# A change to a kernel

A Trainium2 kernel in Tile. Each change is traced through the code before it is run; then its result is given, and at the end why.

## The inputs

From the reference program:

~~~python
D_MODEL = 2048
BATCH = 1
SEQ = 256
DEPTH = 1
HEAD_DIM = 128
N_HEADS_A = 8
N_HEADS_B = 8
D_A = N_HEADS_A * HEAD_DIM
D_B = N_HEADS_B * HEAD_DIM
D_MIX = D_A + D_B
IDX_HEADS = 16
IDX_DIM = 64
DSA_TOPK_MAX = 256
MOBA_BLOCK = 256
MOBA_TOPK_MAX = 3
DSA_Q_CHUNK = 64
MOBA_Q_CHUNK = 16
RMS_EPS = 1e-6
NEG_INF = -1e30
COL_WIDTHS = [D_A, D_A, D_A, D_A,
              IDX_HEADS * IDX_DIM, IDX_DIM, IDX_HEADS,
              D_B, D_B, D_B, D_B]
D_IN = sum(COL_WIDTHS)
COL_SPLITS = [int(s) for s in np.cumsum(COL_WIDTHS)[:-1]]
CHUNK = 64
N_META = 16
D_ATTN = D_MODEL // 2
ATTN_HEADS = D_ATTN // HEAD_DIM
POOL_WINDOWS = (2, 4, 8, 16)
N_POOL_GROUPS = len(POOL_WINDOWS)
D_POOL = D_MODEL // 2
POOL_GROUP_DIM = D_POOL // N_POOL_GROUPS
D_FF = 11 * D_MODEL // 4
CONV_WIDTH = 3
Q_BLOCK = 128
EPS = 1e-6
SPLIT_SIZES = (D_ATTN, D_ATTN, D_ATTN, ATTN_HEADS, D_POOL, D_MODEL, D_MODEL)
SPLIT_IDX = tuple(int(i) for i in np.cumsum(SPLIT_SIZES)[:-1])
def setup_inputs(seed=0):
    out = dict(first_inputs(seed))
    for name, value in second_inputs(seed + 1).items():
        if name != "x":
            out[name + "_2"] = value
    return out
def setup_inputs(seed=0):
    import zlib
    import numpy as np
    out = dict(_drawn_inputs(seed))
    spreads = {}
    factors = {'b_ada': 5.698,
     'g_norm': 4.213,
     'q_norm_a': 8.0,
     'k_norm_a': 8.0,
     'k_norm_idx': 5.832,
     'q_norm_b': 8.0,
     'k_norm_b': 8.0,
     'mix_pre_g_2': 3.045,
     'mix_post_g_2': 13.31,
     'ffn_pre_g_2': 9.49,
     'ffn_conv_b_2': 10.053,
     'ffn_post_g_2': 20.787}
    for name, (base, spread) in spreads.items():
        noise = np.random.default_rng([zlib.crc32(name.encode()), seed]).standard_normal(out[name].shape)
        drawn = base * np.exp(spread * noise) if base else spread * noise
        out[name] = __import__('jax').numpy.asarray(drawn.astype(out[name].dtype))
    for name, factor in factors.items():
        out[name] = (out[name] * factor).astype(out[name].dtype)
    return out
~~~

## The kernel

This version passes the check below. Parts that the changes do not touch are left out, as marked.

~~~python
from contextlib import ExitStack
import numpy as np
import concourse.bass as bass
import concourse.bacc as bacc
import concourse.tile as tile
from concourse import mybir
from concourse._compat import with_exitstack
from concourse.bass_utils import run_bass_kernel_spmd
F32 = mybir.dt.float32
F32R = mybir.dt.float32r
BF16 = mybir.dt.bfloat16
AF = mybir.ActivationFunctionType
ALU = mybir.AluOpType
AX = mybir.AxisListType
PSUM = bass.MemoryType.PSUM
RAW, HI, LO, PAIRS = 8, 4, 4, 44
P = 128
D = 2048
KC = D // P
T = 256
NM = 16
TM = T + NM
Q0 = NM - 2
TQ = TM - Q0
H = 8
IH, ID = 16, 64
TOPK = 64
EPS = 1e-6
FF = 11 * D // 4
NFF = FF // P
NHALF = 2
FH = NFF // NHALF
KS = (3, 4, 4, 5)
KGROUPS = tuple((sum(KS[:j]), n) for j, n in enumerate(KS))
BIG = 1e33
NEG = -1e30
GONE = -3e38
SLOPES = [2.0 ** -(i + 1) for i in range(H)]
WINDOWS = (2, 4, 8, 16)
TMB = [("ka", 1024), ("qa", 0), ("va", 2048), ("kb", 6224), ("qb", 5200)]
C_ZA, C_QI, C_KI, C_VB, C_ZB = 3072, 4096, 5120, 7248, 8272
VEC = {}
def _vec_layout():
    at = 0
    for name, n in (("bada", 48), ("gnorm", 16), ("qna", 1), ("kna", 1), ("kni", 1), ("qnb", 1), ("knb", 1),
                    ("pre", 16), ("bq", 8), ("bk", 8), ("bv", 8), ("bf", 1), ("bu", 8), ("bga", 16), ("bgp", 16),
                    ("psc", 8), ("post", 16), ("fpre", 16), ("cw", 3 * 88), ("cb", 88)):
        VEC[name] = (at, n)
        at += n
    return at
NVEC = _vec_layout()
def pack(inp):
# ... lines 53 to 55 left out
    out["xT"] = a["x"][0].T.reshape(KC, P, T).transpose(1, 0, 2)
    out["metaT"] = a["meta_tokens_2"].T.reshape(KC, P, NM).transpose(1, 0, 2)
    wa = a["w_ada"][0].T.reshape(48, P, 2, 1024)
    out["wada"] = wa.transpose(0, 2, 1, 3)
    def fm(w):
        k, n = w.shape
        t = w.reshape(k // 1024, 8, P, n // P, P)
        return t.transpose(3, 0, 2, 1, 4).reshape(n // P, k // 1024, P, 1024)
    def tk(w):
        k, n = w.shape
        return w.reshape(k // P, P, n // 512, 512).transpose(2, 0, 1, 3)
    w = a["w_in"][0]
    out["w1t"] = np.concatenate([tk(w[:, c:c + 1024]) for _, c in TMB])
    out["w1q"] = tk(w[:, C_QI:C_QI + 1024])
    out["w1i"] = w[:, C_KI:C_KI + 80].reshape(2, 8, P, 80).transpose(0, 2, 1, 3).reshape(2, P, 640)
# ... lines 71 to 87 left out
    out["fpost"] = np.broadcast_to(a["ffn_post_g_2"][0].reshape(4, 1, 512), (4, P, 512))
    vec = np.zeros((P, NVEC), f)
    def put(name, v):
        at, n = VEC[name]
        v = np.asarray(v)
        if v.shape[0] % P == 0:
            vec[:, at:at + n] = v.reshape(n, P).T
        else:
            vec[:v.shape[0], at] = v
    put("bada", a["b_ada"][0])
    put("gnorm", a["g_norm"][0])
    put("qna", a["q_norm_a"][0])
    put("kna", a["k_norm_a"][0])
    put("kni", np.concatenate([a["k_norm_idx"][0]] * 2))
    put("qnb", a["q_norm_b"][0])
    put("knb", a["k_norm_b"][0])
    put("pre", a["mix_pre_g_2"][0])
    put("bq", b[:1024])
    put("bk", b[1024:2048])
    put("bv", b[2048:3072])
    put("bf", b[3072:3080])
    put("bu", b[3080:4104])
    put("bga", b[4104:6152])
    put("bgp", b[6152:])
    put("psc", a["pool_scale_2"][0])
    put("post", a["mix_post_g_2"][0])
    put("fpre", a["ffn_pre_g_2"][0])
    put("cw", a["ffn_conv_w_2"][0].reshape(-1))
    put("cb", a["ffn_conv_b_2"][0])
    out["cT"] = a["c"][0].reshape(KC, P).T
    out["vec"] = vec
    return {k: np.ascontiguousarray(v) for k, v in out.items()}
@with_exitstack
def tile_hybrid_layers(ctx: ExitStack, tc: tile.TileContext, i: dict, out: bass.AP, dbg=None):
    nc = tc.nc
    dbg = dbg or (lambda *a: None)
    cp = ctx.enter_context(tc.tile_pool(name="const", bufs=1))
    wp = ctx.enter_context(tc.tile_pool(name="weights", bufs=1))
    up = ctx.enter_context(tc.tile_pool(name="pairs", bufs=PAIRS))
    sp = ctx.enter_context(tc.tile_pool(name="small", bufs=2))
    pm = ctx.enter_context(tc.tile_pool(name="pm", bufs=4, space=PSUM))
    pS = ctx.enter_context(tc.tile_pool(name="ps", bufs=2, space=PSUM))
    pT = ctx.enter_context(tc.tile_pool(name="pt", bufs=2, space=PSUM))
    keep = tc.keep_in_program_order
    def pair(name, shape=(P, 2, TM), dt=F32):
        return up.tile(list(shape), dt, name=name, tag="pair")
    def bank(name, f=2):
        return pair(name, (P, f, 512 // f))
    def tmp(name):
        return sp.tile([P, TM], F32, name=name, tag="tmp", bufs=4)
    def big(name):
        return sp.tile([P, 432], F32, name=name, tag="big", bufs=4)
    def ps_mm():
        return pm.tile([P, 512], F32, name="mm", tag="mm")
    def ps_s():
        return pS.tile([P, 512], F32, name="sc", tag="s")
    def ps_t():
        return pT.tile([P, 512], F32, name="tp", tag="t")
    def wraw(src, n=1024):
        r_ = wp.tile([P, 1024], F32, name="wr", tag="wr", bufs=RAW)
        d = r_[:, :n]
        if len(src.shape) == 3:
            d = d.rearrange("p (a b) -> p a b", a=src.shape[1])
        nc.sync.dma_start(d, src)
        return r_
    def wload(src, n=1024):
        r_ = wraw(src, n)
        h = wp.tile([P, 1024], F32R, name="wh", tag="wh", bufs=HI)
        lo = wp.tile([P, 1024], F32R, name="wl", tag="wl", bufs=LO)
        nc.scalar.copy(h[:, :n], r_[:, :n])
        nc.vector.tensor_tensor(lo[:, :n], r_[:, :n], h[:, :n].bitcast(F32), op=ALU.subtract)
        return h, lo
    def act_pair():
        t = pair("ap", dt=F32R)
        return t[:, 0, :], t[:, 1, :]
    def split(src, n):
        h, lo = act_pair()
        nc.scalar.copy(h[:, :n], src)
        nc.vector.tensor_tensor(lo[:, :n], src, h[:, :n].bitcast(F32), op=ALU.subtract)
        return h, lo
    def split_scaled(src, col, n):
        h, lo = act_pair()
        nc.scalar.activation(h[:, :n], src, AF.Copy, scale=col)
        nc.vector.scalar_tensor_tensor(lo[:, :n], src, col, h[:, :n].bitcast(F32), op0=ALU.mult, op1=ALU.subtract)
        return h, lo
    def mm3(ps, l, r_, start, stop):
        if len(l) == 1 or len(r_) == 1:
            nc.tensor.matmul(ps, l[-1], r_[-1], start=start, stop=stop)
            return
        nc.tensor.matmul(ps, l[0], r_[0], start=start, stop=False)
        nc.tensor.matmul(ps, l[0], r_[1], start=False, stop=False)
        nc.tensor.matmul(ps, l[1], r_[0], start=False, stop=stop)
    def cut(t, s):
        return tuple(x[:, s] for x in t)
    def fm_chunk(tiles, acts, n, first=0, m=P, off=0):
        ps = ps_mm()
        total = sum(t[1] for t in tiles)
        at = 0
        for src, nk in tiles:
            w = wload(src, nk * m)
            for j in range(nk):
                mm3(ps[:m, :n], cut(w, slice(j * m, (j + 1) * m)), cut(acts[first + at], slice(off, off + n)),
                    at == 0, at == total - 1)
                at += 1
        return ps
    def square(src, n):
        q = tmp("sq")[:, :n]
        nc.scalar.activation(q, src, AF.Square)
        return q
    def sumsq_add(ssum, src, n, first):
        if first:
            nc.scalar.activation(ssum[:, :n], src, AF.Square)
        else:
            nc.vector.tensor_tensor(ssum[:, :n], ssum[:, :n], square(src, n), op=ALU.add)
    def hold_clock(src, n):
        ps = ps_mm()
        for _ in range(n):
            nc.tensor.matmul(ps[:, :src.shape[-1]], ones, src, start=True, stop=True)
    def rsqrt_of(parts, count, n, ps=None, warm=0):
        ps = (ps_t() if ps is None else ps)[:, :n]
        for j, q in enumerate(parts):
            nc.tensor.matmul(ps, ones, q[:, :n], start=j == 0, stop=j == count - 1)
        y = sp.tile([P, TM], F32, name="rinv", tag="rinv", bufs=2)[:, :n]
        v_ = tmp("rv")[:, :n]
        t = tmp("rt")[:, :n]
        nc.scalar.activation(t, ps, AF.Ln, bias=eps, scale=1.0 / D)
        nc.scalar.activation(y, t, AF.Exp, scale=-0.5)
        nc.vector.tensor_scalar(v_, ps, 1.0 / D, EPS, op0=ALU.mult, op1=ALU.add)
        if warm:
            hold_clock(v_, warm)
        nc.vector.tensor_tensor(t, y, y, op=ALU.mult)
        nc.vector.scalar_tensor_tensor(t, t, -0.5, v_, op0=ALU.mult, op1=ALU.mult)
        nc.vector.scalar_tensor_tensor(y, t, 1.5, y, op0=ALU.add, op1=ALU.mult)
        return y
    def warm_ln():
        tc.keep_in_program_order(nc.scalar.preload_act_table_set("natural_log_exp_and_others"))
    def ssum_tile():
        return sp.tile([P, TM], F32, name="ss", tag="ss", bufs=2)
    r = cp.tile([P, KC, TM], F32, name="r")
    vec = cp.tile([P, NVEC], F32, name="vec")
    sc = cp.tile([P, 2, KC], F32, name="sc")
    nc.scalar.dma_start(sc[:, 0, :], i["cT"])
    nc.scalar.preload_act_table_set("exp_and_others")
    for j in range(4):
        nc.sync.dma_start(r[:, 4 * j:4 * j + 4, NM:], i["xT"][:, 4 * j:4 * j + 4, :])
    w00 = []
    for c in (0, 16):
        w00 += [wraw(i["wada"][c, hf]) for hf in range(2)]
        if c == 0:
            nc.sync.dma_start(vec, i["vec"])
    def v(name, j=0, n=1):
        at = VEC[name][0] + j
        return vec[:, at:at + n]
    ones = cp.tile([P, P], F32, name="ones")
    nc.vector.memset(ones, 1.0)
    eps = cp.tile([P, 1], F32, name="eps")
    nc.vector.memset(eps, EPS)
    ident = cp.tile([P, P], F32, name="ident")
    nc.gpsimd.memset(ident, 1.0)
    nc.gpsimd.affine_select(ident, ident, pattern=[[-1, P]], compare_op=ALU.is_equal, fill=0.0, base=0, channel_multiplier=1)
    ps = ps_t()
    for _ in range(5):
        nc.tensor.matmul(ps[:, :P], ones, ones, start=True, stop=True)
    nc.scalar.activation(sc[:, 1, :], sc[:, 0, :], AF.Tanh, scale=0.5)
    nc.vector.scalar_tensor_tensor(sc[:, 1, :], sc[:, 1, :], 1.0, sc[:, 0, :], op0=ALU.add, op1=ALU.mult)
    cB = cp.tile([P, 2, 1024], F32, name="cB")
    for j in range(4):
        ps = ps_mm()
        for q in range(4):
            k = 4 * j + q
            nc.tensor.matmul(ps[:, q * P:q * P + P], sc[:, 1, k:k + 1].to_broadcast([P, P]), ident, start=True, stop=True)
        nc.vector.tensor_scalar(cB[:, j // 2, (j % 2) * 512:(j % 2) * 512 + 512], ps, 0.5, None, op0=ALU.mult)
    neghalf = cp.tile([P, 16], F32, name="neghalf")
    nc.gpsimd.memset(neghalf, -0.5)
    HALF = (slice(0, 128), slice(128, 384))
    dist = pair("dist", (P, 384))
    for b, s in enumerate(HALF):
        n = s.stop - s.start
        nc.gpsimd.iota(dist[:, s], pattern=[[-1, n]], base=128 * b, channel_multiplier=1, allow_small_or_imprecise_dtypes=True)
        nc.gpsimd.affine_select(dist[:, s], dist[:, s], pattern=[[-1, n]], compare_op=ALU.is_ge, fill=BIG, base=128 * b, channel_multiplier=1)
    mod = cp.tile([P, 48], F32, name="mod")
    mpart = cp.tile([P, 48, 3], F32, name="mpart")
    qg = cp.tile([P, 2], F32, name="qg")
    nc.gpsimd.tensor_scalar(mpart[:, :, 2], v("bada", 0, 48), 0.0, None, op0=ALU.add)
    nc.gpsimd.tensor_scalar(mpart[:, 16:32, 2], mpart[:, 16:32, 2], 1.0, None, op0=ALU.add)
    nc.vector.tensor_scalar(qg[:, 0:1], v("qna"), P ** -0.5, None, op0=ALU.mult)
    nc.vector.tensor_scalar(qg[:, 1:2], v("qnb"), P ** -0.5, None, op0=ALU.mult)
    junk = [pair("junk", (P, 1024), BF16) for _ in range(2)]
    def ada(col, ws=None):
        for hf in range(2):
            w = ws.pop(0) if ws else wraw(i["wada"][col, hf])
            nc.vector.tensor_tensor_reduce(junk[hf], w, cB[:, hf, :], 1.0, 0.0, op0=ALU.mult, op1=ALU.add,
                                           accum_out=mpart[:, col, hf:hf + 1])
    def mod_sum(c0, n):
        nc.vector.tensor_reduce(mod[:, c0:c0 + n], mpart[:, c0:c0 + n, :], axis=AX.X, op=ALU.add)
    hA = {}
    RINV = [None]
    def make_h(k):
        x = tmp("xh")[:, :T]
        nc.vector.scalar_tensor_tensor(x, r[:, k, NM:], v("gnorm", k), RINV[0], op0=ALU.mult, op1=ALU.mult)
        nc.vector.tensor_reduce(mod[:, k:k + 17:16], mpart[:, k:k + 17:16, :], axis=AX.X, op=ALU.add)
        h, lo = act_pair()
        nc.scalar.activation(h[:, :T], x, AF.Identity, scale=mod[:, 16 + k:17 + k], bias=mod[:, k:k + 1])
        nc.scalar.activation(x, x, AF.Identity, scale=mod[:, 16 + k:17 + k], bias=mod[:, k:k + 1])
        nc.vector.tensor_tensor(lo[:, :T], x, h[:, :T].bitcast(F32), op=ALU.subtract)
        hA[k] = (h, lo)
    NG = len(KGROUPS)
    acc = {}
    def acc_add(key, ps, g):
        if g == 0 or key in resident:
            acc[key] = bank("acc")
            nc.scalar.copy(acc[key].rearrange("p a b -> p (a b)"), ps)
        else:
            d = acc[key].rearrange("p a b -> p (a b)")
            nc.vector.tensor_tensor(d, ps, d, op=ALU.add)
    def k_tiles(src, k0, n):
        k = k0
        while k < k0 + n:
            m = min(2, k0 + n - k)
            yield [(k + j, j * 512) for j in range(m)], w_at(src, k, m)
            k += m
    def w_at(src, k, m):
        return wload(src[k:k + m].rearrange("a p f -> p a f"), m * 512)
    resident = {("ka", b, hf): None for b in range(2) for hf in range(2)}
    def tm_block(g, nm, b, src, k0, n):
        keys = [(nm, b, hf) for hf in range(2)]
        pss = []
        for hf, key in enumerate(keys):
            if key in resident:
                if g == 0:
                    resident[key] = ps_s() if hf == 0 else ps_t()
                pss.append(resident[key])
            else:
                pss.append(ps_mm())
        for ks, w in k_tiles(src, k0, n):
            for k, o in ks:
                for hf in range(2):
                    first = k == (0 if keys[hf] in resident else k0)
                    last = k == (KC if keys[hf] in resident else k0 + n) - 1
                    mm3(pss[hf], cut(hA[k], slice(hf * 128, hf * 128 + 128)), cut(w, slice(o, o + 512)), first, last)
        for hf, key in enumerate(keys):
            if key not in resident or g == NG - 1:
                acc_add(key, pss[hf], g)
    def quad(g, k0, n):
        pss = {}
        tiles = {}
        out = []
        def begin():
            for b in range(4):
                for hf in range(2):
                    key = (TMB[b // 2][0], b % 2, hf)
                    if key in resident:
                        if g == 0:
                            resident[key] = ps_s() if hf == 0 else ps_t()
                        pss[key] = resident[key]
                    else:
                        pss[key] = ps_mm()
        def load(k):
            m = min(2, k0 + n - k)
            for b in range(4):
                w = w_at(i["w1t"][b], k, m)
                for j in range(m):
                    tiles[b, k + j] = w, j * 512
        def step(k):
            if k == k0:
                begin()
            if (k - k0) % 2 == 0 and (0, k) not in tiles:
                load(k)
            for b in range(4):
                w, o = tiles.pop((b, k))
                for hf in range(2):
                    key = (TMB[b // 2][0], b % 2, hf)
                    mm3(pss[key], cut(hA[k], slice(hf * 128, hf * 128 + 128)), cut(w, slice(o, o + 512)),
                        k == (0 if key in resident else k0), k == (KC if key in resident else k0 + n) - 1)
            if k == k0 + n - 1:
                for key, ps in pss.items():
                    if key not in resident or g == NG - 1:
                        acc_add(key, ps, g)
        return [(1.38 * 4, k, lambda k=k: step(k)) for k in range(k0, k0 + n)], load
    def fq_block(g, b, src, k0, n):
        ws = list(k_tiles(src, k0, n))
        for j in range(2):
            ps = ps_mm()
            for f in (2 * j, 2 * j + 1):
                for ks, w in ws:
                    for k, o in ks:
                        mm3(ps[:, (f % 2) * T:(f % 2) * T + T], cut(w, slice(o + f * P, o + f * P + P)), cut(hA[k], slice(0, T)),
                            k == k0, k == k0 + n - 1)
            acc_add(("qi", 2 * b + j), ps, g)
    def ki_block():
        ps = fm_chunk([(i["w1i"][0], 8), (i["w1i"][1], 8)], hA, T, m=ID + IH)
        t = tmp("ki")
        nc.scalar.copy(t[:ID + IH, :T], ps[:ID + IH, :T])
        tp = ps_mm()
        for hf in range(2):
            nc.tensor.transpose(tp[:, hf * 128:hf * 128 + ID + IH], t[:ID + IH, hf * 128:hf * 128 + 128], ident[:ID + IH, :ID + IH])
        return [tp[:, hf * 128:hf * 128 + ID + IH] for hf in range(2)]
    def group_steps(g):
        k0, n = KGROUPS[g]
        st, load = quad(g, k0, n)
        st += [(1.38 * n, k0 + n - 1, lambda b=b: fq_block(g, b, w1q[b], k0, n)) for b in range(2)]
        st += [(1.38 * n, k0 + n - 1, lambda b=b: tm_block(g, TMB[b // 2][0], b % 2, i["w1t"][b], k0, n)) for b in range(4, 10)]
        return st, load
    def ada_steps(k):
        def last():
            ada(16 + k)
            make_h(k)
        return [lambda: ada(k), last]
    def run(steps, ahead, at):
        for cost, k, f in steps:
            while ahead and (ahead[0][0] < at + cost or ahead[0][1] <= k):
                ahead.pop(0)[2]()
            f()
            at += cost
        return at
    w1q = [i["w1q"][b] for b in range(2)]
    warm_ln()
    sqs = []
    for j in range(8):
        q = bank("sq")
        nc.scalar.activation(q, r[:, 2 * j:2 * j + 2, NM:], AF.Square)
        if j >= 4 and j % 2 == 1:
            nc.vector.tensor_tensor(sqs[-1], sqs[-1], q, op=ALU.add)
        else:
            sqs.append(q)
    nsum = [q[:, j, :] for q in sqs for j in range(2)]
    RINV[0] = rsqrt_of(nsum, len(nsum), T)
    for c in (0, 16):
        ada(c, w00)
    make_h(0)
    groups = [group_steps(g) for g in range(NG)]
    groups[0][1](0)
    ahead = []
    t = 0
    for g in range(NG - 1):
        k0, n = KGROUPS[g + 1]
        length = 16.6 * KGROUPS[g][1]
        a = (5.5 * KGROUPS[g][1] if g == 0 else 5.5 * (KGROUPS[g][1] - 1))
        z = length + 5.5 * (n - 1) - 9
        ahead += [(t + a + (z - a) * (j + e / 2) / (n - 0.5), k0 + j, f) for j in range(n) for e, f in enumerate(ada_steps(k0 + j))]
        t += length
    ahead = [(0, k, f) for k in range(1, KS[0]) for f in ada_steps(k)] + ahead
    at = 0
    for g in range(NG - 1):
        at = run(groups[g][0], ahead, at)
        if g == 0:
            keep(nc.sync.dma_start(r[:, :, :NM], i["metaT"]))
    heads = {}
    def head_norm(key, gain):
        nss = sp.tile([P, 16], F32, name="nss", bufs=2)
        nrs = sp.tile([P, 16], F32, name="nrs", bufs=2)
        for blk in range(2):
            for f in range(2):
                a = acc[key, blk, f].rearrange("p a b -> p (a b)")
                for h in range(4):
                    sqt = tmp("sq")
                    at = blk * 8 + f * 4 + h
                    nc.scalar.activation(sqt[:, :P], a[:, h * P:h * P + P], AF.Square, accum_out=nss[:, at:at + 1])
        nc.vector.tensor_scalar(nss, nss, 1.0 / P, EPS, op0=ALU.mult, op1=ALU.add)
        nc.gpsimd.tensor_tensor(nrs, nss, neghalf, op=ALU.pow)
        for blk in range(2):
            av = [acc[key, blk, f].rearrange("p a b -> p (a b)").rearrange("p (h d) -> p h d", h=4) for f in range(2)]
            for f in range(2):
                at = blk * 8 + f * 4
                nc.vector.tensor_tensor(av[f], av[f], nrs[:, at:at + 4, None].to_broadcast([P, 4, P]), op=ALU.mult)
            for pr in range(2):
                t = ps_t()
                for h in range(2):
                    for f in range(2):
                        nc.tensor.transpose(t[:, h * T + f * 128:h * T + f * 128 + 128], av[f][:, 2 * pr + h, :], ident)
                d = bank("hT")
                nc.scalar.activation(d.rearrange("p a b -> p (a b)"), t, AF.Copy, scale=gain)
                heads[key, 4 * blk + 2 * pr] = d[:, 0, :]
                heads[key, 4 * blk + 2 * pr + 1] = d[:, 1, :]
    at = run(groups[NG - 1][0][:KS[-1]], ahead, at)
    steps = [f for _, _, f in groups[NG - 1][0][KS[-1]:]]
    head_norm("ka", v("kna"))
    kiw = ki_block()
    kq = pair("kq", (P, 2, 2, ID))
    wix = sp.tile([P, 2, IH], F32, name="wix", bufs=1)
    kss = sp.tile([P, 2], F32, name="kss", bufs=1)
    krs = sp.tile([P, 2], F32, name="krs", bufs=1)
    for hf in range(2):
        sqt = tmp("sq")
        nc.scalar.activation(sqt[:, :ID], kiw[hf][:, :ID], AF.Square, accum_out=kss[:, hf:hf + 1])
        nc.scalar.activation(wix[:, hf, :], kiw[hf][:, ID:ID + IH], AF.Copy, scale=IH ** -0.5)
    nc.vector.tensor_scalar(kss, kss, 1.0 / ID, EPS, op0=ALU.mult, op1=ALU.add)
    nc.gpsimd.tensor_tensor(krs, kss, neghalf[:, :2], op=ALU.pow)
    for hf in range(2):
        for j in range(2):
            nc.vector.tensor_scalar(kq[:, hf, j, :], kiw[hf][:, :ID], krs[:, hf:hf + 1], None, op0=ALU.mult)
    kiT = pair("kiT", (P, T))
    def ki_transpose():
        tp = ps_t()
        for hf in range(2):
            nc.tensor.transpose(tp[:, hf * 128:hf * 128 + 128], kq[:, hf].rearrange("p a b -> p (a b)"), ident)
        nc.scalar.activation(kiT, tp[:, :T], AF.Copy, scale=v("kni"))
    score = pair("score", (P, 384))
    def index_head(hh):
        b = ID * (hh % 2)
        ch = hh // 2
        qt = acc["qi", ch // 2][b:b + ID, ch % 2, :]
        L = ps_s()
        nc.tensor.matmul(L[:, 0:128], qt[:, 0:128], kiT[b:b + ID, 0:128], start=True, stop=True)
        nc.tensor.matmul(L[:, 128:384], qt[:, 128:256], kiT[b:b + ID, :], start=True, stop=True)
        rl = big("rl")
        nc.scalar.activation(rl[:, :384], L[:, :384], AF.Relu, scale=ID ** -0.5)
        for hf, s in enumerate(HALF):
            w = wix[:, hf, hh:hh + 1]
            if hh == 0:
                nc.vector.tensor_scalar(score[:, s], rl[:, s], w, None, op0=ALU.mult)
            else:
                nc.vector.scalar_tensor_tensor(score[:, s], rl[:, s], w, score[:, s], op0=ALU.mult, op1=ALU.add)
    distm = pair("distm", (P, 384))
    m8 = sp.tile([P, 2, 8], F32, name="m8", bufs=1)
    def topk_start():
        for b, s in enumerate(HALF):
            nc.gpsimd.affine_select(score[:, s], score[:, s], pattern=[[-1, s.stop - s.start]], compare_op=ALU.is_ge, fill=NEG,
                                    base=128 * b, channel_multiplier=1)
    def topk_round():
        for hf, s in enumerate(HALF):
            nc.vector.max(m8[:, hf, :], score[:, s])
            nc.vector.match_replace(score[:, s], m8[:, hf, :], score[:, s], GONE)
    def topk_end():
        nc.vector.tensor_scalar(distm, score, -2e38, BIG, op0=ALU.is_gt, op1=ALU.mult)
        nc.vector.tensor_tensor(distm, distm, dist, op=ALU.add)
    gate_cols = list(range(32, 48))
    def next_gate():
        if gate_cols:
            ada(gate_cols.pop(0))
    for s_ in steps[:2]:
        s_()
# ... lines 520 to 524 left out
        for _ in range(4):
# ... lines 526 to 541 left out
    def silu2(z, src):
        n = src.shape[-1]
        t = bank("th").rearrange("p a b -> p (a b)")[:, :n]
        nc.scalar.activation(t, src, AF.Tanh, scale=0.5)
        nc.vector.scalar_tensor_tensor(z, t, 1.0, src, op0=ALU.add, op1=ALU.mult)
    def z_chunk(zi):
        ps = fm_chunk([(i["w1z"][zi, 0], 8), (i["w1z"][zi, 1], 8)], hA, T)
        if zi % 2 == 0:
            zt[zi // 2] = bank("z")
        silu2(zt[zi // 2][:, zi % 2, :], ps[:, :T])
    yA = {}
    def attn1(hh, qk, kk, vk, bias, at):
        q, k = heads[qk, hh], heads[kk, hh]
        va = [acc[vk, hh // 4, f].rearrange("p a b -> p (a b)")[:, (hh % 4) * P:(hh % 4) * P + P] for f in range(2)]
        S = ps_s()
        nc.tensor.matmul(S[:, 0:128], q[:, 0:128], k[:, 0:128], start=True, stop=True)
        nc.tensor.matmul(S[:, 128:384], q[:, 128:256], k, start=True, stop=True)
        bt = sp.tile([P, 384], F32, name="bt", tag="bt", bufs=2)
        nc.scalar.activation(bt, bias, AF.Copy, scale=-SLOPES[hh])
        ns, p = big("ns"), big("p")
        mx = sp.tile([P, 3], F32, name="mx", tag="mx", bufs=3)
        sm = sp.tile([P, 3], F32, name="sm", tag="sm", bufs=3)
        rs = sp.tile([P, 3], F32, name="rs", tag="rs", bufs=3)
        for hf, s in enumerate(HALF):
            nc.vector.tensor_tensor_reduce(ns[:, s], S[:, s], bt[:, s], -1.0, 3e38,
                                           op0=ALU.add, op1=ALU.min, accum_out=mx[:, hf:hf + 1])
        for hf, s in enumerate(HALF):
            nc.scalar.activation(p[:, s], ns[:, s], AF.Exp, scale=-1.0, bias=mx[:, hf:hf + 1], accum_out=sm[:, hf:hf + 1])
        nc.vector.reciprocal(rs[:, :2], sm[:, :2])
        for hf, s in enumerate(HALF):
            nc.vector.tensor_scalar(p[:, s], p[:, s], rs[:, hf:hf + 1], None, op0=ALU.mult)
        t = ps_t()
        for j in range(3):
            nc.tensor.transpose(t[:, j * 128:j * 128 + 128], p[:, j * 128:j * 128 + 128], ident)
        pt = big("pt")
        nc.scalar.copy(pt[:, :384], t[:, :384])
        y = ps_t()
        nc.tensor.matmul(y[:, 0:128], va[0], pt[:, 0:128], start=True, stop=True)
        nc.tensor.matmul(y[:, 128:256], va[0], pt[:, 128:256], start=True, stop=False)
        nc.tensor.matmul(y[:, 128:256], va[1], pt[:, 256:384], start=False, stop=True)
        z = zt[at // 2][:, at % 2, :]
        nc.vector.scalar_tensor_tensor(z, y[:, :T], 0.5, z, op0=ALU.mult, op1=ALU.mult)
# ... lines 584 to 589 left out
    for b in range(2):
        pss = [ps_mm() for _ in range(2)]
        for a, (ks, w) in enumerate(k_tiles(i["w1v"][b], 0, KC)):
            for k, o in ks:
                for hf in range(2):
                    mm3(pss[hf], cut(hA[k], slice(hf * 128, hf * 128 + 128)), cut(w, slice(o, o + 512)), k == 0, k == KC - 1)
            if a % 2 == 1:
                hh = b * 4 + a // 2
                attn1(hh, "qa", "ka", "va", distm, hh)
            next_gate()
        for hf in range(2):
            acc_add(("vb", b, hf), pss[hf], 0)
    for zi in range(8):
        z_chunk(8 + zi)
# ... lines 604 to 611 left out
    for part in range(2):
        for f in range(KC):
            ps = fm_chunk([(i["wout"][f, part], 8)], yA, T, first=8 * part)
            nc.vector.scalar_tensor_tensor(r[:, f, NM:], ps[:, :T], mod[:, 32 + f:33 + f], r[:, f, NM:],
                                           op0=ALU.mult, op1=ALU.add)
            if part == 0 and f == 0:
                attn1(7, "qb", "kb", "vb", dist, 15)
            if part == 1:
# ... lines 620 to 622 left out
                if f == KC - 2:
                    warm_ln()
    dbg("r1", r)
    rinv = rsqrt_of((ss, square(r[:, KC - 1, :], TM)), 2, TM)
    mask = pair("mask", (P, 432))
    nc.gpsimd.memset(mask, 0.0)
    for s, n, base in ((0, 144, 16), (144, 272, 144), (416, 16, 14)):
        nc.gpsimd.affine_select(mask[:, s:s + n], mask[:, s:s + n], pattern=[[-1, n]], compare_op=ALU.is_ge, fill=NEG,
                                base=base, channel_multiplier=1)
    def proj(ch, n, off):
        ps = fm_chunk([(i["w2"][ch, 0], 8), (i["w2"][ch, 1], 8)], rg, n, off=off)
        t = tmp("pj")
        nc.vector.tensor_tensor(t[:, :n], ps[:, :n], rinv[:, off:off + n], op=ALU.mult)
        return t
    bqs = cp.tile([P, 8], F32, name="bqs")
    nc.vector.tensor_scalar(bqs, v("bq", 0, 8), P ** -0.5, None, op0=ALU.mult)
    fl = [pair("fl", (8, TM)) for j in range(3)]
    def forget():
        psf = fm_chunk([(i["w2f"].rearrange("p k f -> p (k f)"), 16)], rg, TM, m=8)
        nc.vector.tensor_tensor(fl[0], psf[:8, :TM], rinv[:8, :], op=ALU.mult)
        nc.vector.tensor_scalar(fl[0], fl[0], v("bf")[:8], -1.0, op0=ALU.add, op1=ALU.mult)
        nc.vector.scalar_tensor_tensor(fl[1], fl[0], -1.0, fl[0], op0=ALU.mult, op1=ALU.max)
        nc.scalar.activation(fl[2], fl[1], AF.Exp, scale=-1.0)
        nc.scalar.activation(fl[1], fl[2], AF.Ln, bias=1.0)
        nc.vector.scalar_tensor_tensor(fl[2], fl[0], 0.0, fl[1], op0=ALU.max, op1=ALU.add)
        cur, nxt, s = 2, 0, 1
        while s < TM:
            nc.vector.tensor_copy(fl[nxt][:, :s], fl[cur][:, :s])
            nc.vector.tensor_tensor(fl[nxt][:, s:], fl[cur][:, s:], fl[cur][:, :TM - s], op=ALU.add)
            cur, nxt = nxt, (1 if nxt == 0 else 0)
            s *= 2
        n2 = pair("n2", (8, 416))
        nc.vector.tensor_copy(n2[:, :144], fl[cur][:, :144])
        nc.vector.tensor_copy(n2[:, 144:], fl[cur])
        bd = pair("bd", (8, 8, 16))
        nc.vector.tensor_tensor(bd, ident[:8, :8, None].to_broadcast([8, 8, 16]), fl[cur][:, None, :16].to_broadcast([8, 8, 16]), op=ALU.mult)
        ps = ps_s()
        nc.tensor.matmul(ps[:2, :P], ones[:8, :2], bd.rearrange("p a b -> p (a b)"), start=True, stop=True)
        m2 = cp.tile([2, P], F32, name="mask2")
        nc.vector.tensor_tensor(m2.rearrange("p (a b) -> p a b", a=8), ps[:2, :P].rearrange("p (a b) -> p a b", a=8),
                                mask[:2, None, 416:432].to_broadcast([2, 8, 16]), op=ALU.add)
        n2h, n2l = (pair("n2p", (8, 416), F32R) for _ in range(2))
        nc.scalar.copy(n2h, n2)
        nc.vector.tensor_tensor(n2l, n2, n2h.bitcast(F32), op=ALU.subtract)
        return (n2h, n2l), m2
    ao = {}
    def qkv(h):
        qk = pair("qk")
        q, k = qk[:, 0, :], qk[:, 1, :]
        t = proj(h, TQ, Q0)
        nc.scalar.activation(q[:, :TQ], t[:, :TQ], AF.Identity, scale=P ** -0.5, bias=bqs[:, h:h + 1])
        t = proj(8 + h, TM, 0)
        nc.scalar.activation(k, t, AF.Identity, bias=v("bk", h))
        t = proj(16 + h, TM, 0)
        vv = tmp("vv")
        nc.scalar.activation(vv, t, AF.Identity, bias=v("bv", h))
        tp = ps_t()
        nc.tensor.transpose(tp[:, 0:128], vv[:, 16:144], ident)
        nc.tensor.transpose(tp[:, 128:256], vv[:, 144:272], ident)
        nc.tensor.transpose(tp[:16, 256:384], vv[:, 0:16], ident)
        vt = pair("vt", (P, 384))
        nc.scalar.copy(vt[:, :256], tp[:, :256])
        nc.scalar.copy(vt[:16, 256:384], tp[:16, 256:384])
        return q, k, vt
    REGS = ((P, slice(2, 130), slice(0, 144), 144), (P, slice(130, 258), slice(144, 416), 272),
            (2, slice(0, 2), slice(416, 432), 16))
    def attn2(h, q, k, vt):
        S = ps_s()
        sel = one8[:, h:h + 1].to_broadcast([8, P])
        mx = sp.tile([P, 3], F32, name="mx", tag="mx", bufs=3)
        sm = sp.tile([P, 3], F32, name="sm", tag="sm", bufs=3)
        rs = sp.tile([P, 3], F32, name="rs", tag="rs", bufs=3)
        ns, p = big("ns"), big("p")
        nc.tensor.matmul(S[:, :416], sel, ncum2[0], start=True, stop=False)
        nc.tensor.matmul(S[:, :416], sel, ncum2[1], start=False, stop=False)
        nc.tensor.matmul(S[:, 0:144], q[:, 2:130], k[:, :144], start=False, stop=False)
        nc.tensor.matmul(S[:, 144:416], q[:, 130:258], k, start=False, stop=True)
        nc.tensor.matmul(S[:2, 416:432], q[:, 0:2], k[:, :16], start=True, stop=True)
        for j, (m, qs, ks, n) in enumerate(REGS):
            b = mask[:m, ks] if j < 2 else mask2[:, 16 * h:16 * h + 16]
            nc.vector.tensor_tensor_reduce(ns[:m, ks], S[:m, ks], b, -1.0, 3e38,
                                           op0=ALU.add, op1=ALU.min, accum_out=mx[:m, j:j + 1])
        for j, (m, qs, ks, n) in enumerate(REGS):
            nc.scalar.activation(p[:m, ks], ns[:m, ks], AF.Exp, scale=-1.0, bias=mx[:m, j:j + 1], accum_out=sm[:m, j:j + 1])
        nc.vector.reciprocal(rs[:, :2], sm[:, :2])
        nc.vector.reciprocal(rs[:2, 2:3], sm[:2, 2:3])
        for j, (m, qs, ks, n) in enumerate(REGS):
            nc.vector.tensor_scalar(p[:m, ks], p[:m, ks], rs[:m, j:j + 1], None, op0=ALU.mult)
        t1 = ps_t()
        nc.tensor.transpose(t1[:, 0:128], p[:, 16:144], ident)
        nc.tensor.transpose(t1[:, 128:256], p[:, 160:288], ident)
        nc.tensor.transpose(t1[:, 256:384], p[:, 288:416], ident)
        t2 = ps_t()
        nc.tensor.transpose(t2[:16, 0:2], p[:2, 416:432], ident[:2, :2])
        nc.tensor.transpose(t2[:16, 2:130], p[:, 0:16], ident)
# ... lines 718 to 720 left out
        q2 = sp.tile([16, TQ], F32, name="q2", tag="q2", bufs=1)
        nc.scalar.copy(q2, t2[:16, :TQ])
        y = ps_t()
        nc.tensor.matmul(y[:, 0:258], vt[:16, 256:384], q2, start=True, stop=False)
        nc.tensor.matmul(y[:, 2:258], vt[:, 0:128], q1[:, 0:256], start=False, stop=False)
        nc.tensor.matmul(y[:, 130:258], vt[:, 128:256], q1[:, 256:384], start=False, stop=True)
        ao[h] = split(y[:, :TQ], TQ)
    one8 = cp.tile([8, 8], F32R, name="one8")
    nc.scalar.copy(one8, ident[:8, :8])
    ncum2, mask2 = forget()
    prev = None
    for h in range(H):
        cur_h = (h,) + qkv(h)
        if prev is not None:
            attn2(*prev)
        prev = cur_h
    u = {}
    dd = {}
    win = [pair("win", (P, NM + TM)) for j in range(2)]
    for t in win:
        nc.vector.memset(t[:, :NM], 0.0)
    def pool_window(j):
        w = WINDOWS[j // 2]
        uj = tmp("u")
        t = proj(24 + j, TM, 0)
        nc.scalar.activation(uj, t, AF.Identity, bias=v("bu", j))
# ... lines 747 to 760 left out
    def pool_out(hf):
        w = wload(i["wpool"][hf])
        banks = [ps_s(), ps_s(), ps_t(), ps_t()]
        for g in range(2):
            for o in range(2):
                ps = banks[2 * g + o]
                for k in range(2):
                    c = (g * 2 + k) * 256 + o * P
                    mm3(ps[:, :TQ], cut(w, slice(c, c + P)), cut(dd[hf * 4 + g * 2 + k], slice(0, TQ)), k == 0, k == 1)
                j = hf * 4 + g * 2 + o
                po[j] = split_scaled(ps[:, :TQ], v("psc", j), TQ)
# ... lines 772 to 778 left out
    hb = cp.tile([P, 32], F32, name="hb")
    nc.vector.tensor_scalar(hb, v("bga", 0, 32), 0.5, None, op0=ALU.mult)
    def gate_tanh(f, j):
        t = proj(32 + 16 * j + f, TQ, Q0)
        if f % 2 == 0:
            gm[f // 2, j] = pair("gm")
        nc.scalar.activation(gm[f // 2, j][:, f % 2, :TQ], t[:, :TQ], AF.Tanh, scale=0.5, bias=hb[:, 16 * j + f:16 * j + f + 1])
    def gated(f, j, ps):
        g = gm[f // 2, j][:, f % 2, :TQ]
        nc.vector.scalar_tensor_tensor(g, g, 1.0, ps[:, :TQ], op0=ALU.add, op1=ALU.mult)
    def pooled(f):
        gated(f, 1, fm_chunk([(i["wpo"][f, 0], 8)], po, TQ))
# ... lines 791 to 812 left out
        ps = fm_chunk([(i["wo2"][f, 0], 8), (i["wo2"][f, 1], 8)], mx2, TQ)
# ... lines 814 to 822 left out
    rinv = rsqrt_of((ss, last), 2, TQ, warm=3)
    def post(k0, n):
        m, rr = mg[k0 // 2][:, k0 % 2:k0 % 2 + n, :TQ], r[:, k0:k0 + n, Q0:]
        keep(nc.vector.tensor_tensor(m, m, rinv[:, None, :].to_broadcast([P, n, TQ]), op=ALU.mult))
        keep(nc.vector.tensor_tensor(rr, m, rr, op=ALU.add))
    todo = []
    for k0, n in ((0, 1), (1, 1)) + tuple((k, 2) for k in range(2, KC, 2)):
# ... lines 830 to 840 left out
    def up_first():
        pss = [ps_s(), ps_s(), ps_t(), ps_t()]
        for a in range(8):
            w = wload(i["wup0"][a])
            for j in range(2):
                k = 2 * a + j
                for f in range(4):
                    o = j * 512 + f * P
                    mm3(pss[f][:, :TQ], cut(w, slice(o, o + P)), cut(rg[k], slice(0, TQ)), k == 0, k == KC - 1)
        return pss
    pss = up_first()
    ups = {}
    def up_chunk(j, e):
        ch = 2 * (j - 2) + e
        return fm_chunk([(i["wup"][ch, 0], 8), (i["wup"][ch, 1], 8)], rg, TQ)
# ... lines 856 to 859 left out
        last = square(r[:, KC - 1, Q0:], TQ)
# ... lines 861 to 863 left out
    rinv = rsqrt_of((ss, last), 2, TQ, ps_mm())
    gg = {}
    def conv(ps, ch):
        a = tmp("ca")
        nc.vector.tensor_tensor(a[:, :TQ], ps[:, :TQ], rinv, op=ALU.mult)
        o = big("co")[:, :T]
        nc.scalar.activation(o, a[:, 2:TQ], AF.Identity, scale=v("cw", 2 * 88 + ch), bias=v("cb", ch))
        nc.vector.scalar_tensor_tensor(o, a[:, 1:TQ - 1], v("cw", 88 + ch), o, op0=ALU.mult, op1=ALU.add)
        nc.vector.scalar_tensor_tensor(o, a[:, 0:T], v("cw", ch), o, op0=ALU.mult, op1=ALU.add)
        return o
    def pair_out(j, og, ov):
        nc.scalar.activation(og, og, AF.Gelu_apprx_tanh)
        nc.vector.tensor_tensor(og, og, ov, op=ALU.mult)
        gg[j] = split(og, T)
# ... lines 878 to 882 left out
    fss = sp.tile([P, 2, 4], F32, name="fss", bufs=1)
    fms = sp.tile([P, 2], F32, name="fms", bufs=1)
    frs = sp.tile([P, 2], F32, name="frs", bufs=1)
    def order(n):
        if n == 1:
            return [(hf, 0, e) for e in range(2) for hf in range(2)]
        return [(hf, q, e) for hf in range(2) for q in range(n) for e in range(2)]
    def down_end(hf, fb, between=lambda: None):
        o = ffa[hf, fb]
        nc.vector.tensor_tensor(o, pss[hf], o, op=ALU.add)
        sq = flat(bank("sqo"))
        nc.scalar.activation(sq, o, AF.Square, accum_out=fss[:, hf, fb:fb + 1])
        between()
        nc.vector.tensor_tensor(o, o, gain[fb], op=ALU.mult)
    def residual_T(*fbs):
        for fb in fbs:
            for hf in range(2):
                t = ps_t()
                for q in range(4):
                    nc.tensor.transpose(t[:, q * P:q * P + P], r[:, 4 * fb + q, NM + hf * P:NM + hf * P + P], ident)
                rT[hf, fb] = flat(bank("rT"))
                nc.scalar.copy(rT[hf, fb], t)
    def flat(t):
        return t.rearrange("p a b -> p (a b)")
# ... lines 907 to 931 left out
    def finish(hf, fb):
        o = ffa[hf, fb]
        keep(nc.vector.scalar_tensor_tensor(o, o, frs[:, hf:hf + 1], rT[hf, fb], op0=ALU.mult, op1=ALU.add))
        (nc.sync, nc.scalar)[fb % 2].dma_start(out[hf * P:hf * P + P, fb * 512:fb * 512 + 512], o)
    def fnorm(hf):
        m = fms[:, hf:hf + 1]
        keep(nc.vector.tensor_reduce(m, fss[:, hf, :], axis=AX.X, op=ALU.add))
        keep(nc.vector.tensor_scalar(m, m, 1.0 / D, EPS, op0=ALU.mult, op1=ALU.add))
        nc.gpsimd.tensor_tensor(frs[:, hf:hf + 1], m, neghalf[:, :1], op=ALU.pow)
# ... lines 941 to 946 left out
def build(arrays, dbg=None):
    nc = bacc.Bacc("TRN2", target_bir_lowering=False, num_devices=1)
    ins = {k: nc.dram_tensor(f"in_{k}_dram", a.shape, F32, kind="ExternalInput").ap() for k, a in arrays.items()}
    out = nc.dram_tensor("out_0_dram", (T, D), F32, kind="ExternalOutput").ap()
    with tile.TileContext(nc, schedule_with_timeline_sim=True) as tc:
        tile_hybrid_layers(tc, ins, out, dbg=(lambda n, t: dbg(nc, n, t)) if dbg else None)
    return nc
def kernel(**inputs):
    arrays = pack(inputs)
    nc = build(arrays)
    res = run_bass_kernel_spmd(nc, [{f"in_{k}_dram": a for k, a in arrays.items()}], core_ids=[0])
    o = res.results[0]["out_0_dram"]
    return np.ascontiguousarray(np.asarray(o).reshape(1, T, D))
~~~

## The check

Each version is built for the chip and then run in the instruction-level simulator with its race detector on. The run must end, and the outputs must be finite and agree with the reference within bounds. A version can fail by a data race, a semaphore race, a deadlock, NaN or inf, wrong values, a read of memory that it has not written, or a refusal by the build. The simulator fills memory that was never written with NaN and refuses most reads of bytes that still belong to an earlier tile. Tile gives a tile its slot at its first write; tiles of one tag take their slots in the order in which the code first writes them, while other ready work may be reordered; a deadlock over slots is found when the kernel is built. The race detector takes semaphore waits and drains, with what follows from them, as order. Queue order serves between TensorE's matmuls and transposes, except in the row-tile case below; on another engine it does not order a compute instruction's write after an earlier compute instruction's read, whatever the distance. It also counts as data races, when nothing orders them, two engines on one PSUM bank and 32-partition quadrant, reads included; two matmuls from different row tiles of one tiling mode into one bank and quadrant; and two Pool instructions in which different Q7 cores both read or both write the same 16 partitions, the cores being counted from each operand's start partition. A wait on an engine's compute instruction covers its earlier compute instructions. Most reads of SBUF or PSUM bytes last written under another tensor's name are refused, padding included.

## Change 1, to the kernel above

~~~diff
--- before.py
+++ after.py
@@ -1,4 +1,4 @@
-from contextlib import ExitStack
+from contextlib import ExitStack, contextmanager
 import numpy as np
 import concourse.bass as bass
 import concourse.bacc as bacc
@@ -129,6 +129,18 @@
     pS = ctx.enter_context(tc.tile_pool(name="ps", bufs=2, space=PSUM))
     pT = ctx.enter_context(tc.tile_pool(name="pt", bufs=2, space=PSUM))
     keep = tc.keep_in_program_order
+    @contextmanager
+    def in_order(*engines):
+        traced = nc.cur_bb.bb.instructions
+        n0 = len(traced)
+        yield
+        last = {}
+        for x in traced[n0:]:
+            if x.engine in engines:
+                if x.engine in last:
+                    tc.add_manual_dep(x, last[x.engine].name, mybir.DependencyInfo(
+                        mybir.DependencyClass.NoSync, mybir.DependencyReason.DATA), reason="in_order")
+                last[x.engine] = x
     def pair(name, shape=(P, 2, TM), dt=F32):
         return up.tile(list(shape), dt, name=name, tag="pair")
     def bank(name, f=2):
@@ -230,11 +242,12 @@
     nc.scalar.preload_act_table_set("exp_and_others")
     for j in range(4):
         nc.sync.dma_start(r[:, 4 * j:4 * j + 4, NM:], i["xT"][:, 4 * j:4 * j + 4, :])
+    nvec = VEC["cw"][0]
     w00 = []
     for c in (0, 16):
         w00 += [wraw(i["wada"][c, hf]) for hf in range(2)]
         if c == 0:
-            nc.sync.dma_start(vec, i["vec"])
+            nc.sync.dma_start(vec[:, :nvec], i["vec"][:, :nvec])
     def v(name, j=0, n=1):
         at = VEC[name][0] + j
         return vec[:, at:at + n]
@@ -282,15 +295,19 @@
         nc.vector.tensor_reduce(mod[:, c0:c0 + n], mpart[:, c0:c0 + n, :], axis=AX.X, op=ALU.add)
     hA = {}
     RINV = [None]
-    def make_h(k):
+    def scaled(k):
         x = tmp("xh")[:, :T]
         nc.vector.scalar_tensor_tensor(x, r[:, k, NM:], v("gnorm", k), RINV[0], op0=ALU.mult, op1=ALU.mult)
+        return x
+    def make_h(k, x=None):
+        x = scaled(k) if x is None else x
         nc.vector.tensor_reduce(mod[:, k:k + 17:16], mpart[:, k:k + 17:16, :], axis=AX.X, op=ALU.add)
         h, lo = act_pair()
         nc.scalar.activation(h[:, :T], x, AF.Identity, scale=mod[:, 16 + k:17 + k], bias=mod[:, k:k + 1])
         nc.scalar.activation(x, x, AF.Identity, scale=mod[:, 16 + k:17 + k], bias=mod[:, k:k + 1])
         nc.vector.tensor_tensor(lo[:, :T], x, h[:, :T].bitcast(F32), op=ALU.subtract)
         hA[k] = (h, lo)
+        return x
     NG = len(KGROUPS)
     acc = {}
     def acc_add(key, ps, g):
@@ -328,6 +345,11 @@
         for hf, key in enumerate(keys):
             if key not in resident or g == NG - 1:
                 acc_add(key, pss[hf], g)
+    hX, whole = {}, {}
+    def whole_weights(k):
+        for b in (2, 3):
+            whole[b, k] = bank("wn").rearrange("p a b -> p (a b)")
+            nc.sync.dma_start(whole[b, k], i["w1t"][b, k])
     def quad(g, k0, n):
         pss = {}
         tiles = {}
@@ -345,15 +367,22 @@
         def load(k):
             m = min(2, k0 + n - k)
             for b in range(4):
+                if (b, k) in tiles or (g == 0 and k < 2 and b > 1):
+                    continue
                 w = w_at(i["w1t"][b], k, m)
                 for j in range(m):
                     tiles[b, k + j] = w, j * 512
         def step(k):
             if k == k0:
                 begin()
-            if (k - k0) % 2 == 0 and (0, k) not in tiles:
+            if (k - k0) % 2 == 0:
                 load(k)
             for b in range(4):
+                if (b, k) in whole:
+                    for hf in range(2):
+                        ps = pss[TMB[b // 2][0], b % 2, hf]
+                        nc.tensor.matmul(ps, hX[k][:, hf * 128:hf * 128 + 128], whole[b, k], start=k == k0, stop=k == k0 + n - 1)
+                    continue
                 w, o = tiles.pop((b, k))
                 for hf in range(2):
                     key = (TMB[b // 2][0], b % 2, hf)
@@ -390,8 +419,9 @@
         return st, load
     def ada_steps(k):
         def last():
+            x = scaled(k)
             ada(16 + k)
-            make_h(k)
+            hX[k] = make_h(k, x)
         return [lambda: ada(k), last]
     def run(steps, ahead, at):
         for cost, k, f in steps:
@@ -401,22 +431,44 @@
             at += cost
         return at
     w1q = [i["w1q"][b] for b in range(2)]
-    warm_ln()
-    sqs = []
-    for j in range(8):
-        q = bank("sq")
-        nc.scalar.activation(q, r[:, 2 * j:2 * j + 2, NM:], AF.Square)
-        if j >= 4 and j % 2 == 1:
-            nc.vector.tensor_tensor(sqs[-1], sqs[-1], q, op=ALU.add)
-        else:
-            sqs.append(q)
-    nsum = [q[:, j, :] for q in sqs for j in range(2)]
-    RINV[0] = rsqrt_of(nsum, len(nsum), T)
-    for c in (0, 16):
-        ada(c, w00)
-    make_h(0)
+    DVE, ACT, PE = nc.vector.engine, nc.scalar.engine, nc.tensor.engine
     groups = [group_steps(g) for g in range(NG)]
-    groups[0][1](0)
+    with in_order(DVE, ACT):
+        warm_ln()
+        sqs = []
+        for j in range(8):
+            q = bank("sq")
+            nc.scalar.activation(q, r[:, 2 * j:2 * j + 2, NM:], AF.Square)
+            if j >= 4 and j % 2 == 1:
+                nc.vector.tensor_tensor(sqs[-1], sqs[-1], q, op=ALU.add)
+            else:
+                sqs.append(q)
+        ps = ps_t()
+        nsum = [q[:, j, :] for q in sqs for j in range(2)]
+        for j, q in enumerate(nsum):
+            nc.tensor.matmul(ps[:, :T], ones, q, start=j == 0, stop=j == len(nsum) - 1)
+        for _ in range(12):
+            keep(nc.tensor.matmul(ps[:, T:], ones, nsum[0], start=True, stop=True))
+        y, v_, t = (tmp(n)[:, :T] for n in ("rinv", "rv", "rt"))
+        nc.scalar.activation(t, ps[:, :T], AF.Ln, bias=eps, scale=1.0 / D)
+        nc.scalar.activation(y, t, AF.Exp, scale=-0.5)
+        nc.scalar.activation(t, y, AF.Square)
+        ada(0, w00)
+        nc.vector.tensor_scalar(v_, ps[:, :T], 1.0 / D, EPS, op0=ALU.mult, op1=ALU.add)
+        nc.vector.scalar_tensor_tensor(t, t, -0.5, v_, op0=ALU.mult, op1=ALU.mult)
+        RINV[0] = pair("rinv1", (P, T))
+        nc.vector.scalar_tensor_tensor(RINV[0], t, 1.5, y, op0=ALU.add, op1=ALU.mult)
+        x0 = scaled(0)
+        ada(16, w00)
+        groups[0][1](0)
+        hX[0] = make_h(0, x0)
+        whole_weights(0)
+        for e in ada_steps(1):
+            e()
+        whole_weights(1)
+        for e in ada_steps(2):
+            e()
+        nc.sync.dma_start(vec[:, nvec:], i["vec"][:, nvec:])
     ahead = []
     t = 0
     for g in range(NG - 1):
@@ -426,7 +478,6 @@
         z = length + 5.5 * (n - 1) - 9
         ahead += [(t + a + (z - a) * (j + e / 2) / (n - 0.5), k0 + j, f) for j in range(n) for e, f in enumerate(ada_steps(k0 + j))]
         t += length
-    ahead = [(0, k, f) for k in range(1, KS[0]) for f in ada_steps(k)] + ahead
     at = 0
     for g in range(NG - 1):
         at = run(groups[g][0], ahead, at)
~~~

### Trace

1. The hunks, in order.
 - H1/H2: a `contextmanager` import, and `in_order`, which adds NoSync edges between successive instructions of the named engines.
 - H3: `vec` is loaded only up to `nvec = VEC["cw"][0]`.
 - H4: `make_h` is split into `scaled` plus the rest, and returns its F32 tile `x` (tag "tmp", 4 slots).
 - H5: `hX`, `whole` and `whole_weights`, which load `w1t[2..3, k]` into "pair" slots.
 - H6: `load` skips tiles present and b>1 for k<2 of group 0; `step` uses plain F32 matmuls where `whole` has the key.
 - H7: `ada_steps` scales before `ada(16 + k)` and stores `hX[k]`.
 - H8: the prologue is rewritten inside `in_order(DVE, ACT)`, with an inline rsqrt, 12 warm matmuls, `rinv1` in a pair slot, early k=1,2 steps and the rest of `vec`.
 - H9: the group 0 entries of `ahead` are removed.

2. `in_order`: does the edge point backwards and close a cycle? The call is `tc.add_manual_dep(x, last[x.engine].name, ...)`, x being the later instruction. The documented form is (from_inst, to_inst.name), and the related helper's edge goes to the earlier instruction from each later one. So x follows `last`: program order on one engine. Such edges form a cycle only if something else needs the reverse order. If `instructions` were a snapshot, `traced[n0:]` would be empty and no edge would be added. Whether a NoSync edge could displace a synced one between the same two instructions is builder behaviour that no printed line shows; the edge only adds an ordering by its stated purpose.

3. `vec`: does anything read past `nvec` before the second DMA? The layout order is bada, gnorm, ..., fpre, cw, cb. Prologue readers use `v("bada", 0, 48)`, `v("qna")`, `v("qnb")`, `v("gnorm", k)`, all below cw. Printed reads of "cw" and "cb" occur only in `conv`, long after `nc.sync.dma_start(vec[:, nvec:], i["vec"][:, nvec:])`. Together the two slices cover every column under the same tensor name, so `conv` finds written bytes.

4. Weight bookkeeping, group 0 (k0=0, n=3).
 - `groups[0][1](0)`: m=min(2,3)=2; b=0,1 fill (0,0),(0,1),(1,0),(1,1); b=2,3 are skipped.
 - `step(0)`: `load(0)` does nothing, since b=0,1 are in `tiles` and b=2,3 hit the skip. b=0,1 pop; b=2,3 find (2,0),(3,0) in `whole`.
 - `step(1)`: an odd offset, no load; (0,1),(1,1) pop, (2,1),(3,1) are in `whole`.
 - `step(2)`: `load(2)`, m=1, loads all four b; all four pop.
 - Group 1 (k0=3, n=4): `step(3)` loads k=3,4 for every b, `step(5)` loads 5,6. The last group (11..15) loads at 11, 13 and 15, m=1 at 15.
 No pop lacks its key.

5. The `whole` matmul: is the accumulation well formed? For b=2, `TMB[1][0]` is "qa", not in `resident`, so `pss` holds a `ps_mm` bank. `start=k == k0` is true at k=0 and false at 1; k=2 goes through `mm3` with first false and last true. One start opens each bank. Stationary is `hX[k][:, hf*128:+128]`, [128,128] F32; moving is [128,512] F32, at the 512-column maximum, and 512 fp32 outputs fill one 2 KiB bank. Neither operand mixes F32R with F32 within an instruction. `w1t[b, k]` has shape [P, 512] by `tk`, matching the flattened `bank("wn")`, which the DMA fills whole.

6. Value of `hX`: is `x` final when the matmul reads it? `make_h` writes h from x, then rewrites x in place as `scale*x+bias`, then forms lo. The returned tile is full-precision h, so x·w replaces the three-part split with the same quantity. Reader and writer are on different engines over tracked tiles, so Tile places the waits.

7. "tmp" slots, 4: could an `hX` tile be evicted before its matmul? First writes in order: rt, rinv, rv, xh0, then xh1, xh2. The 5th and 6th take two of the slots of rt, rinv and rv, whose last readers are the two `scalar_tensor_tensor` lines before `scaled(0)`. The 7th is xh3 in `ahead`: with t=0, a=16.5, z=57.3, `ada(3)` is due at 16.5, but the step that creates xh3 is due at about 22.3. `step(2)` ends at 16.56, so xh3 comes after `step(0..2)` and takes the one left of the slots of rt, rinv and rv; the 8th needs any free slot, such as that of xh0, whose last matmul is in `step(0)`. Every needed release precedes its demand in code order, so no slot cycle forms.

8. The rsqrt bank. The sums accumulate in `ps[:, :T]`; 12 matmuls with start=True then write `ps[:, T:]` of the same bank. The Trainium skill's PSUM page says a first_mm clears the written-bits of the whole bank on the written quadrants but not the data. After the sum group's last matmul that costs nothing. Could a warm matmul, ready as soon as `nsum[0]` exists, be placed inside the group? Both are in one PSUM tensor and one bank; Tile tracks dependencies by bank, and a TensorE pair gets queue order, so the code order is kept. The same structure carries `fq_block`, whose two halves each start in one bank. Ln on ACT and the DVE `tensor_scalar` both read that bank; the two engines are serialised by the same bank tracking. The unread columns `T:` never reach any value.

9. Arithmetic: t = Ln(ps/D+eps); y = Exp(-0.5t); t = y²; v_ = ps/D+EPS; t = -0.5·t·v_; RINV = (t+1.5)·y. That is the earlier Newton step, with the square moved to ACT. `eps` and `ones` are memset earlier. All tiles are written over [:, :T] before being read.

10. Pair slots, 44: does `rinv1` exhaust them? It lives until `make_h(15)`, which is forced before the k=15 step of the last group. With all 16 hA, 20 acc banks from group 0, dist and two junk, that is 39, plus `rinv1` = 40; the four `wn` are gone after `step(1)`. The ka banks come after `step(15)`, when `rinv1` is free. In the prologue the load is smaller: eight sq, three fixed, `rinv1`, three hA and four wn.

11. "wr"/"wh"/"wl" slots: `w00` holds 4 of 8; `load(0)` takes 2 raw and 2 of the 4 hi and lo slots; `ada(1)` takes 2 more raw. `ada(17)` then needs slots that `ada(0)` has released, and the DVE chain runs `ada(0)` earlier. `ada_steps(2)` follows likewise. PSUM tag "t": the rsqrt bank is freed by the `v_` read before `begin` takes two residents.

12. Removed `ahead` entries: k=1,2 now run in the prologue, k=0 by `make_h(0, x0)`; `KS[0]`=3, so none is missed or doubled. `w00` serves `ada(0)` then `ada(16)`, its load order. `mod` for k is reduced only after both its columns' `ada`.

13. Weighing: no certain fault emerged. Riskiest is the start=True warm matmul sharing the sum's bank, closed by bank-level order on `ps`; next is `hX` in a four-slot tag, closed by the count in step 7. Residual doubt lies in how the builder treats the manual edges. The forecast is a pass.

Verdict before the run: it passes the check (chance of passing: 86 in 100).

### Result

The version passed the check.

## Why change 1 passed

A near version read memory that it had not written, or went out of bounds:

~~~text
RuntimeError: Attempt to read data for sbuf tensor vec_77 (id: 7) accessed memory that's uninitialized
~~~

From that version to this one:

~~~diff
--- before.py
+++ after.py
@@ -243,5 +243,5 @@
     for j in range(4):
         nc.sync.dma_start(r[:, 4 * j:4 * j + 4, NM:], i["xT"][:, 4 * j:4 * j + 4, :])
-    nvec = VEC["gnorm"][0] + VEC["gnorm"][1]
+    nvec = VEC["cw"][0]
     w00 = []
     for c in (0, 16):
~~~

The place most easily broken is the cut column in `nc.sync.dma_start(vec[:, :nvec], i["vec"][:, :nvec])`. `vec` is now filled in two pieces, and the second, `vec[:, nvec:]`, is traced only after `ada_steps(2)`. Every read traced before that must stay below `nvec`.

From `_vec_layout`, "bada" fills columns 0 to 47, "gnorm" 48 to 63, "qna" is column 64, "qnb" is 67, and "cw" starts at 190. `nvec = VEC["cw"][0]` is therefore 190, and the early readers (`v("bada", 0, 48)`, `v("qna")`, `v("qnb")`, `v("gnorm", k)`) all lie inside the first load. The printed reads of "cw" and "cb" stand in `conv`, after both loads.

The near version set the cut to 48 + 16 = 64. Columns 64 and 67 are then unwritten when `nc.vector.tensor_scalar(qg[:, 0:1], v("qna"), ...)` and its "qnb" twin are traced, with the write coming later in code. Tile's dependencies can only make that later write follow the read. The message names `vec_77` as uninitialized; it names no reader, so the `qg` line is the likely one.

The rule, from the check and the message: for most reads, the bytes must be written before the first read in code order.

On a chip. No chip run of this version is shown, and a pass in the simulator leaves that open.

The trace in hindsight. The forecast was right. Step 3 decided it: it asked whether anything reads past `nvec` before the second DMA and closed this by the layout order and the early readers, which is exactly where the near version broke. Step 13 ranked the warm matmul and `hX` above it, though the near version failed at the `vec` cut. Recounted: 20 group 0 banks are 4 + 4 + 12; the pair sum is 16 + 20 + 3 + 1 = 40; `ada(3)` falls due at 16.5 and the creation of xh3 at about 22.3, against 16.56 for the end of `step(2)`. Step 2 left the manual edges to unseen builder behaviour; the pass settles, for the build and simulator, that they formed no cycle and displaced no needed wait.

To carry over. When one load of a packed constant tile is split in two, compute the cut column from the layout and check that every slice read in code before the second load lies wholly below it.
